# A change to a kernel

A Trainium2 kernel in Tile for eight cores. Each change is traced through the code before it is run; then its result is given, and at the end why.

## The inputs

From the reference program:

~~~python
D_MODEL = 2048
BATCH = 1
SEQ = 256
DEPTH = 1
CHUNK = 64
N_LEFT_CHUNKS = 8
BAND = (N_LEFT_CHUNKS + 1) * CHUNK
ATT_WIDTH = D_MODEL // 2
ATT_HEADS = 8
ATT_HEAD_DIM = ATT_WIDTH // ATT_HEADS
MAX_REL = 128
REL_SIZE = 2 * MAX_REL + 1
GRN_WIDTH = D_MODEL - ATT_WIDTH
GRN_HEADS = 8
GRN_KEY_DIM = GRN_WIDTH // GRN_HEADS
GRN_VAL_DIM = GRN_WIDTH // GRN_HEADS
MIX_WIDTH = ATT_WIDTH + GRN_WIDTH
IN_COLS = 3 * ATT_WIDTH + 4 * GRN_WIDTH
D_FF = -(-8 * D_MODEL // (3 * 256)) * 256
EPS = 1e-6
kernel_name = "hybrid_chunk_attn_hgrn2_block"
_drawn_inputs = setup_float32
def setup_float32(seed: int = 0) -> dict:
    key = jax.random.key(0)
    ks = jax.random.split(key, 16)
    f32 = jnp.float32
    x = jax.random.normal(ks[0], (BATCH, SEQ, D_MODEL), f32)
    norm1_gain = 1.0 + 0.02 * jax.random.normal(ks[1], (DEPTH, D_MODEL), f32)
    w_in = jax.random.normal(ks[2], (DEPTH, D_MODEL, IN_COLS), f32) * D_MODEL ** -0.5
    rel_bias = 0.1 * jax.random.normal(ks[3], (DEPTH, ATT_HEADS, REL_SIZE), f32)
    lower_bounds = 0.1 * jax.random.normal(ks[4], (DEPTH + 1, GRN_WIDTH), f32)
    grn_norm_gain = 1.0 + 0.02 * jax.random.normal(ks[5], (DEPTH, GRN_VAL_DIM), f32)
    attn_out_gain = 1.0 + 0.02 * jax.random.normal(ks[6], (DEPTH, ATT_WIDTH), f32)
    w_out = jax.random.normal(ks[7], (DEPTH, MIX_WIDTH, D_MODEL), f32) * MIX_WIDTH ** -0.5
    norm2_gain = 1.0 + 0.02 * jax.random.normal(ks[8], (DEPTH, D_MODEL), f32)
    w_gate = jax.random.normal(ks[9], (DEPTH, D_MODEL, D_FF), f32) * D_MODEL ** -0.5
    w_up = jax.random.normal(ks[10], (DEPTH, D_MODEL, D_FF), f32) * D_MODEL ** -0.5
    w_down = jax.random.normal(ks[11], (DEPTH, D_FF, D_MODEL), f32) * D_FF ** -0.5
    final_gain = 1.0 + 0.02 * jax.random.normal(ks[12], (D_MODEL,), f32)
    return {"x": x, "norm1_gain": norm1_gain, "w_in": w_in, "rel_bias": rel_bias,
            "lower_bounds": lower_bounds, "grn_norm_gain": grn_norm_gain,
            "attn_out_gain": attn_out_gain, "w_out": w_out, "norm2_gain": norm2_gain,
            "w_gate": w_gate, "w_up": w_up, "w_down": w_down, "final_gain": final_gain}
def setup_float32(seed=0):
    import zlib
    import numpy as np
    out = dict(_drawn_inputs(seed))
    spreads = {}
    factors = {'lower_bounds': 8.0,
     'grn_norm_gain': 6.814,
     'attn_out_gain': 4.566,
     'norm2_gain': 4.718,
     'final_gain': 2.903}
    for name, (base, spread) in spreads.items():
        noise = np.random.default_rng([zlib.crc32(name.encode()), seed]).standard_normal(out[name].shape)
        drawn = base * np.exp(spread * noise) if base else spread * noise
        out[name] = __import__('jax').numpy.asarray(drawn.astype(out[name].dtype))
    for name, factor in factors.items():
        out[name] = (out[name] * factor).astype(out[name].dtype)
    return out
def setup_inputs():
    return {k: jnp.asarray(v).astype(jnp.bfloat16) for k, v in setup_float32(0).items()}
~~~

## The kernel

This version passes the check below.

~~~python
import concourse.bass as bass
from concourse import mybir
BF = mybir.dt.bfloat16
F32 = mybir.dt.float32
U8 = mybir.dt.uint8
ACT = mybir.ActivationFunctionType
ALU = mybir.AluOpType
AXX = mybir.AxisListType.X
EPS = 1e-6
G8 = [list(range(8))]
A8 = ("core_a", "core_b", "hbm")
SCALE = 128 ** -0.5
SYNC = mybir.DependencyInfo(mybir.DependencyClass.Sync, mybir.DependencyReason.DATA)
def input_shard_spec():
    return {
        "rel_bias": (None, A8, None),
        "lower_bounds": (None, A8),
        "attn_out_gain": (None, A8),
        "w_out": (None, None, A8),
        "norm2_gain": (None, A8),
        "w_gate": (None, None, A8),
        "w_up": (None, None, A8),
        "w_down": (None, None, A8),
        "final_gain": (A8,),
    }
def kernel(tc, ins, outs):
    nc = tc.nc
    with tc.sbuf_pool(name="sb", bufs=1) as sb:
        with tc.manual_schedule():
            _body(tc, nc, ins, outs, sb)
def _body(tc, nc, ins, outs, sb):
    with tc.psum_pool(name="ps", bufs=1) as pp:
        _stages(tc, nc, ins, outs, sb, pp)
def _stages(tc, nc, ins, outs, sb, pp):
    turn = [0, 8]
    def bank(dt=F32, j=None):
        if j is None:
            j = 7 - turn[0] % turn[1]
            turn[0] += 1
        return pp.tile([128, 512 if dt == F32 else 1024], dt, name=f"bank{j}", tag=f"bank{j}")
    def T(name, shape, dt=BF, tag=None):
        return sb.tile(shape, dt, name=name, **({"tag": tag} if tag else {}))
    V, A, P, PE, SP = nc.vector, nc.scalar, nc.gpsimd, nc.tensor, nc.sync
    wm = T("wm", [128, 512])
    V.memset(wm[:].bitcast(F32), 0.0)
    def warm(n, wj=None):
        wb = bank(j=wj)
        for _ in range(n):
            PE.matmul(wb[:], lhsT=wm[:, 0:128], rhs=wm[:], start=True, stop=True)
    warm(5)
    inflight = []
    def load(out, in_, depth=4, after=(), eng=SP):
        i_ = eng.dma_start(out=out, in_=in_).ins
        deps = [d for d in after]
        if depth and len(inflight) >= depth:
            deps.append(inflight[-depth])
        for d in deps:
            tc.add_manual_dep(i_, d.name, SYNC, reason="load pacing")
        inflight.append(i_)
        return i_
    x = ins["x"][0]
    xs = T("xs", [128, 2, 2048])
    xsf = xs[:].rearrange("p h c -> p (h c)")
    xv = x.rearrange("(h p) c -> p h c", p=128)
    for c in range(4):
        load(xs[:, :, c * 512:(c + 1) * 512], xv[:, :, c * 512:(c + 1) * 512], depth=0)
    pid = SP.partition_id()
    par = pid % 2
    pr = pid // 2
    wv = ins["w_in"][0].rearrange("(k p) c -> p k c", p=128)
    winb = T("winb", [128, 3, 16, 256])
    win = [winb[:, r] for r in range(3)]
    wg_own = T("wgown", [128, 16, 128])
    tbase = [4096 - par * 1024, par * 1024, 5120 - par * 3072]
    qoff = [((pr + 3 - r) % 4) * 256 for r in range(3)]
    col = [SP.snap(tbase[r] + qoff[r]) for r in range(3)]
    gcol = SP.snap(pid * 128 + 6144)
    owncol = SP.snap(pid * 256)
    def load_win(r, k0, k1, **kw):
        load(win[r][:, k0:k1, :], wv[:, k0:k1, bass.ds(col[r], 256)], **kw)
    A.preload_act_table_set("natural_log_exp_and_others")
    g1r = T("g1r", [16, 128])
    A.dma_start(out=g1r[:], in_=ins["norm1_gain"][0].rearrange("(k p) -> k p", p=128))
    apid = A.partition_id()
    acol = A.snap((4096 - (apid % 2) * 1024) + ((apid // 2 + 3) % 4) * 256)
    for c in range(4):
        load(win[0][:, 4 * c:4 * c + 4, :], wv[:, 4 * c:4 * c + 4, bass.ds(acol, 256)], depth=0, eng=A)
    identf = T("identf", [128, 128], F32)
    P.memset(identf[:], 0.0)
    P.affine_select(out=identf[:], in_=identf[:], compare_op=ALU.not_equal, fill=1.0, base=0,
                    pattern=[[-1, 128]], channel_multiplier=1)
    ident = T("ident", [128, 128])
    V.tensor_copy(ident[:], identf[:])
    rext = nc.dram_tensor("rext", [512], BF)
    rb = ins["rel_bias"][0]
    P.dma_start(out=rext[0:257].rearrange("(o c) -> o c", o=1), in_=rb[0:1, 0:257])
    P.dma_start(out=rext[257:512].rearrange("(c o) -> c o", o=1), in_=rb[0:1, 256:257].broadcast_to([255, 1]))
    lbr = T("lbr", [128, 2])
    P.dma_start(out=lbr[:], in_=ins["lower_bounds"].rearrange("r p -> p r"))
    gn = T("gn", [128, 1])
    P.dma_start(out=gn[:], in_=ins["grn_norm_gain"].rearrange("o p -> p o"))
    ag = T("ag", [128, 1])
    P.dma_start(out=ag[:], in_=ins["attn_out_gain"].rearrange("o p -> p o"))
    g2 = T("g2", [128, 2])
    P.dma_start(out=g2[:], in_=ins["norm2_gain"][0].rearrange("(b p) -> p b", p=128))
    fg = T("fg", [128, 256])
    P.dma_start(out=fg[:], in_=ins["final_gain"][:].rearrange("(o c) -> o c", o=1).broadcast_to([128, 256]))
    anti = T("anti", [128, 128])
    P.memset(anti[:], 0.0)
    P.affine_select(out=anti[:], in_=anti[:], compare_op=ALU.not_equal, fill=1.0, base=-127,
                    pattern=[[1, 128]], channel_multiplier=1)
    cmf = T("cmf", [128, 128], F32)
    P.memset(cmf[:], 1.0)
    P.affine_select(out=cmf[:], in_=cmf[:], compare_op=ALU.is_ge, fill=0.0, base=0,
                    pattern=[[1, 128]], channel_multiplier=-1)
    ones = T("ones", [128, 128])
    V.memset(ones[:], 1.0)
    ones8 = T("ones8", [8, 128], F32)
    V.memset(ones8[:], 1.0)
    epsb = T("epsb", [128, 1], F32)
    V.memset(epsb[:], EPS)
    g1p = bank(BF)
    PE.transpose(g1p[:, 0:16], g1r[:], ident[0:16, 0:16])
    g1 = T("g1", [128, 16], F32)
    V.tensor_copy(g1[:], g1p[:, 0:16])
    sndb = T("sndb", [128, 3, 8, 256])
    rcvb = T("rcvb", [128, 3072], F32)
    snd = [sndb[:, 0], sndb[:, 1], sndb[:, 1]]
    rcv2 = [rcvb[:, 1024 * r:1024 * r + 1024].bitcast(BF).rearrange("p (s t) -> p s t", s=8) for r in range(2)]
    rcv = [rcv2[0], rcv2[1], rcv2[1]]
    for r in (0, 2):
        P.memset(snd[r].rearrange("p s t -> p (s t)").bitcast(F32), 0.0)
    hk = T("hk", [128, 2, 128])
    for b in range(2):
        src = rext[1 + 128 * b:1 + 128 * b + 128]
        P.dma_start(out=hk[:, b, :], in_=bass.AP(tensor=src.tensor, offset=src.offset, ap=[[1, 128], [1, 128]]))
    def rsqrt_mean(out, in_, n, tmp):
        p = out.shape[0]
        A.activation(tmp, in_, ACT.Ln, bias=epsb[0:p, :], scale=1.0 / n)
        A.activation(out, tmp, ACT.Exp, scale=-0.5)
    vpid = V.partition_id()
    vpr = vpid // 2
    vq = [V.snap(((vpr + 3 - r) % 4) * 2) for r in range(3)]
    vp0 = V.snap(((vpr + 1) % 4) * 2)
    xt = T("xt", [128, 16, 256])
    xo = T("xo", [128, 2, 2, 128], F32)
    junk = xo[:, 0].rearrange("p b t -> p (b t)").bitcast(BF)
    mx = [T(f"mx{h}", [128, 2, 128]) for h in range(2)]
    mall = [T(f"mall{h}", [128, 8, 2, 128]) for h in range(2)]
    sa = [T(f"sa{h}", [1, 128], F32) for h in range(2)]
    saall = [T(f"saall{h}", [8, 128], F32) for h in range(2)]
    x2g = [T(f"x2g{h}", [128, 2, 128]) for h in range(2)]
    h2b = T("h2b", [128, 2, 8, 2, 128])
    h2 = [h2b[:, h] for h in range(2)]
    sx = [T(f"sx{h}", [1, 128], F32) for h in range(2)]
    sxall = [T(f"sxall{h}", [8, 128], F32) for h in range(2)]
    sndf = sndb[:].rearrange("p r s t -> p (r s t)")
    ff = [sndf[:, 768 * h:768 * h + 768].rearrange("p (n t) -> p n t", n=6) for h in range(2)]
    gsb, slb, usb = [sndf[:, 1536 * i:1536 * i + 1536].bitcast(F32).rearrange("p (n t) -> p n t", n=6)
                     for i in (1, 2, 3)]
    falla = [T(f"falla{h}", [128, 8, 3, 128]) for h in range(2)]
    fallb = [T(f"fallb{h}", [128, 8, 2, 128]) for h in range(2)]
    fall5 = [mall[h][:].rearrange("p r s t -> p (r s t)")[:, 0:1152].rearrange("p (r t) -> p r t", r=9) for h in range(2)]
    fin = [T(f"fin{h}", [128, 128], F32) for h in range(2)]
    finall = [rcvb[:, 1024 * h:1024 * h + 1024].rearrange("p (r c) -> p r c", r=8) for h in range(2)]
    ssf = [T(f"ssf{h}", [128, 1], F32) for h in range(2)]
    ssall = [T(f"ssall{h}", [128, 8, 1], F32) for h in range(2)]
    wo = T("wo", [128, 16, 256])
    wov = ins["w_out"][0].rearrange("(k p) c -> p k c", p=128)
    wgu = T("wgu", [128, 16, 2, 704])
    gv = ins["w_gate"][0].rearrange("(k p) c -> p k c", p=128)
    uv = ins["w_up"][0].rearrange("(k p) c -> p k c", p=128)
    wl = xsf[:, 0:2048].rearrange("p (k c) -> p k c", k=16)
    wd = winb[:].rearrange("p r k c -> p (r k c)").rearrange("p (r b c) -> p r b c", r=8, b=6)
    dv = ins["w_down"][0].rearrange("(r q) c -> r q c", q=704)
    def load_gu(c0, c1, **kw):
        for c in range(c0, c1):
            load(wgu[:, 2 * c:2 * c + 2, 0, :], gv[:, 2 * c:2 * c + 2, :], **kw)
            load(wgu[:, 2 * c:2 * c + 2, 1, :], uv[:, 2 * c:2 * c + 2, :])
    shared = [t[:] for t in [rcvb] + mall + saall + [h2b] + sxall + ssall + falla + fallb]
    with tc.collective(replica_groups=G8, shared_outs=shared, sems=23) as cc:
        sems = list(cc.sems)
        def send(dst, src, pattern="R p f -> S p R f", a2a=False):
            s = sems.pop(0)
            kw = {"rearrange": pattern} if a2a else {"repeat": pattern}
            inc = cc.remote_dma_broadcast_einops(dst, src, remote_sem=s, **kw)
            return (s, inc, dst)
        def recv(tok):
            cc.wait_inc(tok[0], tok[1], acquire=[tok[2]])
        ss1 = T("ss1", [128, 2, 4], F32)
        pj = [None] * 3
        def proj(r, k0, k1):
            if k0 == 0:
                pj[r] = bank()
            for k in range(k0, k1):
                for b in range(2):
                    PE.matmul(pj[r][:, b * 256:(b + 1) * 256], lhsT=win[r][:, k, b * 128:(b + 1) * 128],
                              rhs=xt[:, k, :], start=(k == 0 and b == 0), stop=(k == 15), skip_group_check=True)
        for c in range(4):
            pt = bank(BF)
            ptv = pt[:].rearrange("p (k h t) -> p k h t", k=4, h=2)
            for k in range(4):
                for h in range(2):
                    cc_ = (4 * c + k) * 128
                    PE.transpose(ptv[:, k, h, :], xs[:, h, cc_:cc_ + 128], ident[:])
            V.tensor_tensor(xt[:, 4 * c:4 * c + 2, :], pt[:, 0:512].rearrange("p (k t) -> p k t", k=2),
                            g1[:, 4 * c:4 * c + 2].unsqueeze(2).broadcast_to([128, 2, 256]), op=ALU.mult)
            for k in (2, 3):
                A.activation(xt[:, 4 * c + k, :], pt[:, 256 * k:256 * k + 256], ACT.Copy,
                             scale=g1[:, 4 * c + k:4 * c + k + 1])
        for c in range(4):
            for h in range(2):
                A.activation(junk, xs[:, h, c * 512:(c + 1) * 512], ACT.Square, accum_out=ss1[:, h, c:c + 1])
        proj(0, 0, 16)
        def evac(r, rb_=None):
            src = pj[r][:].rearrange("p (b t) -> p b t", b=2)
            dst = snd[r][:, bass.ds(vq[r], 2), :]
            if rb_ is None:
                return V.tensor_copy(dst, src)
            return V.tensor_tensor(dst, src, rb_[:].unsqueeze(1).broadcast_to([128, 2, 256]), op=ALU.mult)
        for c in range(4):
            load_win(1, 4 * c, 4 * c + 4)
        for c in range(2):
            load_win(2, 4 * c, 4 * c + 4)
        e0 = evac(0)
        a0 = send(rcv[0], snd[0], "R p S f -> S p R f", a2a=True)
        for c in range(2, 4):
            load_win(2, 4 * c, 4 * c + 4, after=[e0.ins] if c == 2 else [])
        mq = T("mq", [1, 128])
        V.memset(mq[:], 0.0)
        V.memset(mq[:, 0:64], 1.0)
        mk = T("mk", [1, 128])
        V.memset(mk[:], 0.0)
        V.memset(mk[:, 64:128], -1e30)
        cm = T("cm", [128, 256], U8)
        for h in range(2):
            V.tensor_copy(cm[:, 128 * h:128 * h + 128], cmf[:])
            V.memset(cm[0:64, 128 * h + 64:128 * h + 128], 0)
        cmask = T("cmask", [128, 256], F32)
        V.memset(cmask[:], 1.0)
        for c in range(4):
            V.memset(cmask[:, 64 * c:64 * c + 1], 0.0)
        at = T("at", [128, 2, 128])
        V.memset(at[:], 0.0)
        load_wg = lambda c, **kw: load(wg_own[:, 4 * c:4 * c + 4, :], wv[:, 4 * c:4 * c + 4, bass.ds(gcol, 128)], **kw)
        proj(1, 0, 16)
        for c in range(4):
            load_wg(c)
        xown_s = T("xown_s", [128, 2, 256])
        load(xown_s[:], xv[:, :, bass.ds(owncol, 256)])
        load_wo = lambda c, **kw: load(wo[:, 4 * c:4 * c + 4, :], wov[:, 4 * c:4 * c + 4, :], **kw)
        for c in (2, 3, 0):
            load_wo(c)
        s1 = T("s1", [128, 2], F32)
        V.tensor_reduce(s1[:], ss1[:], axis=AXX, op=ALU.add)
        rs1 = T("rs1", [128, 2], F32)
        s1t = T("s1t", [128, 2], F32)
        rsqrt_mean(rs1[:], s1[:], 2048, s1t[:])
        lbe = T("lbe", [128, 4], F32)
        V.tensor_tensor(lbe[:, 0:1], lbr[:, 1:2], lbr[:, 0:1], op=ALU.subtract)
        A.activation(lbe[:, 0:1], lbe[:, 0:1], ACT.Exp)
        V.tensor_scalar(lbe[:, 0:1], lbe[:, 0:1], 1.0, None, op0=ALU.add)
        V.reciprocal(lbe[:, 1:2], lbe[:, 0:1])
        V.tensor_scalar(lbe[:, 2:3], lbe[:, 1:2], -1.0, 1.0, op0=ALU.mult, op1=ALU.add)
        gnf = T("gnf", [128, 1], F32)
        V.tensor_copy(gnf[:], gn[:])
        agf = T("agf", [128, 1], F32)
        V.tensor_copy(agf[:], ag[:])
        g2f = T("g2f", [128, 2], F32)
        V.tensor_copy(g2f[:], g2[:])
        rbp = bank()
        for h in range(2):
            PE.matmul(rbp[:, h * 128:(h + 1) * 128], lhsT=rs1[:, h:h + 1].broadcast_to([128, 128]),
                      rhs=identf[:], start=True, stop=True)
        rbc = T("rbc", [128, 256], F32)
        A.copy(rbc[:], rbp[:, 0:256])
        rbs = T("rbs", [128, 256], F32)
        A.activation(rbs[:], rbp[:, 0:256], ACT.Copy, scale=SCALE ** 0.5)
        proj(2, 0, 16)
        f32t = lambda i: xsf[:, 512 * i:512 * i + 512].bitcast(F32)
        fs, ft, kt, lf, qs, enb, qf = [f32t(i) for i in range(7)]
        fq, qr = [sndf[:, 4096 + 1024 * i:5120 + 1024 * i].bitcast(F32).rearrange("p (s t) -> p s t", s=2) for i in range(2)]
        recv(a0)
        def raw(i):
            V.tensor_tensor(qr[:, i, :], rcv[0][:, bass.ds(vp0 + i, 1), :].rearrange("p o t -> p (o t)"), rbc[:], op=ALU.mult)
            V.tensor_scalar(fq[:, i, :], qr[:, i, :], -40.0, None, op0=ALU.max)
        raw(0)
        evac(1, rbs)
        raw(1)
        A.activation(fs, fq[:, 0, :], ACT.Exp, scale=-1.0)
        A.activation(fs, fs, ACT.Ln, bias=1.0)
        A.activation(fs, fs, ACT.Exp, scale=-1.0)
        V.tensor_scalar(ft, fs, lbe[:, 2:3], lbe[:, 1:2], op0=ALU.mult, op1=ALU.add)
        A.activation(lf, ft, ACT.Ln)
        A.activation(qs, fq[:, 1, :], ACT.Exp, scale=-1.0)
        A.activation(qs, qs, ACT.Ln, bias=1.0)
        A.activation(qs, qs, ACT.Exp, scale=-1.0)
        P.tensor_scalar(kt, ft, -1.0, 1.0, op0=ALU.mult, op1=ALU.add)
        P.tensor_tensor(qf, qr[:, 1, :], qs, op=ALU.mult)
        bt = T("bt", [128, 256], F32)
        V.tensor_tensor_scan(bt[:], cmask[:], lf, 0.0, op0=ALU.mult, op1=ALU.add)
        eb = T("eb", [128, 256], F32)
        A.activation(enb, bt[:], ACT.Exp, scale=-1.0)
        A.activation(eb[:], bt[:], ACT.Exp)
        e2 = evac(2)
        a12 = send(rcv[1], snd[1], "R p S f -> S p R f", a2a=True)
        load_wo(1, after=[e2.ins])
        load_gu(0, 1)
        load(wgu[:, 2:4, 0, :], gv[:, 2:4, :])
        turn[0], turn[1] = 0, 6
        gp = bank()
        for k in range(16):
            PE.matmul(gp[:, 0:256], lhsT=wg_own[:, k, :], rhs=xt[:, k, :], start=(k == 0), stop=(k == 15))
        epid = PE.partition_id()
        pp1 = [PE.snap(((epid // 2 + 2) % 4) * 2 + i) for i in range(2)]
        pp2 = [PE.snap(((epid // 2 + 3) % 4) * 2 + i) for i in range(2)]
        kd = T("kd", [128, 256])
        V.tensor_tensor(kd[:], kt, enb, op=ALU.mult)
        qd = T("qd", [128, 256])
        V.tensor_tensor(qd[:], qf, eb[:], op=ALU.mult)
        kl = T("kl", [128, 256])
        ebl = eb[:].rearrange("p (c t) -> p c t", c=4)[:, :, 63:64]
        V.tensor_tensor(kl[:].rearrange("p (c t) -> p c t", c=4), kd[:].rearrange("p (c t) -> p c t", c=4),
                        ebl.broadcast_to([128, 4, 64]), op=ALU.mult)
        aps = bank()
        for h in range(2):
            PE.matmul(aps[:, h * 128:(h + 1) * 128], lhsT=kd[:, h * 128:(h + 1) * 128], rhs=qd[:, h * 128:(h + 1) * 128],
                      start=True, stop=True)
        klp = bank(BF)
        for h in range(2):
            PE.transpose(klp[:, h * 128:(h + 1) * 128], kl[:, h * 128:(h + 1) * 128], ident[:])
        gr = T("gr", [128, 256], F32)
        gc = T("gc", [128, 256], F32)
        gsg = T("gsg", [128, 256], F32)
        sg = T("sg", [128, 256], F32)
        V.tensor_tensor(gr[:], gp[:, 0:256], rbc[:], op=ALU.mult)
        V.tensor_scalar(gc[:], gr[:], -40.0, None, op0=ALU.max)
        klt = T("klt", [128, 2, 128])
        V.tensor_copy(klt[:].rearrange("p h k -> p (h k)"), klp[:, 0:256])
        for h in range(2):
            V.copy_predicated(at[:, h, :], cm[:, 128 * h:128 * h + 128], aps[:, 128 * h:128 * h + 128])
        A.activation(gsg[:], gc[:], ACT.Exp, scale=-1.0)
        A.activation(gsg[:], gsg[:], ACT.Ln, bias=1.0)
        scs, nms = [], []
        for h in range(2):
            sc = bank()
            for kb in range(h + 1):
                o = sc[:, kb * 128:(kb + 1) * 128]
                PE.matmul(o, lhsT=hk[:, h - kb, :], rhs=anti[:], start=(kb == 0), stop=False, skip_group_check=True)
                if kb == h:
                    PE.matmul(o, lhsT=mq[:], rhs=mk[:], start=False, stop=False, skip_group_check=True)
            scs.append(sc)
        warm(2, wj=1)
        recv(a12)
        vtp = bank(BF)
        vt = T("vt", [128, 2, 2, 128])
        vtv = vtp[:, 0:512].rearrange("p (a b c) -> p a b c", a=2, b=2)
        vi, va = vt[:, 0], vt[:, 1]
        part = lambda q, b: rcv[1][:, bass.ds(q, 1), b * 128:(b + 1) * 128].rearrange("p o t -> p (o t)")
        def values(h):
            for i in range(2):
                PE.transpose(vtv[:, i, h, :], part(pp2[i], h), ident[:])
        def values_c(h):
            A.activation(vt[:, :, h, :], vtv[:, :, h, :], ACT.Copy, scale=rs1[:, h:h + 1])
        def scores(h):
            for kb in range(h + 1):
                PE.matmul(scs[h][:, kb * 128:(kb + 1) * 128], lhsT=part(pp1[0], h), rhs=part(pp1[1], kb),
                          start=False, stop=True, skip_group_check=True)
            nm = T(f"nm{h}", [128, 1], F32)
            V.tensor_reduce(nm[:], scs[h][:, 0:128 * (h + 1)], axis=AXX, op=ALU.max, negate=True)
            nms.append(nm)
        values(0)
        values_c(0)
        A.activation(gsg[:], gsg[:], ACT.Exp, scale=-1.0)
        for h in range(2):
            hs = slice(128 * h, 128 * h + 128)
            P.tensor_tensor(sg[:, hs], gr[:, hs], gsg[:, hs], op=ALU.mult)
        scores(0)
        scores(1)
        values(1)
        pe_, rsum, rinv, pbs, pts = [], [], [], [], []
        for h in range(2):
            nk = 128 * (h + 1)
            pe_.append(T(f"pe{h}", [128, nk], F32))
            rsum.append(T(f"rsum{h}", [128, 1], F32))
            rinv.append(T(f"rinv{h}", [128, 1], F32))
            pbs.append(T(f"pb{h}", [128, nk]))
            pts.append(T(f"pt{h}", [128, nk]))
        def softexp(h):
            A.activation(pe_[h][:], scs[h][:, 0:128 * (h + 1)], ACT.Exp, bias=nms[h][:], accum_out=rsum[h][:])
        def softnorm(h):
            V.reciprocal(rinv[h][:], rsum[h][:])
            V.tensor_scalar(pbs[h][:], pe_[h][:], rinv[h][:], None, op0=ALU.mult)
        def soft_t(h):
            ptp = bank(BF, 0)
            for kb in range(h + 1):
                PE.transpose(ptp[:, kb * 128:(kb + 1) * 128], pbs[h][:, kb * 128:(kb + 1) * 128], ident[:])
            return ptp
        def soft_c(h, ptp):
            A.copy(pts[h][:], ptp[:, 0:128 * (h + 1)])
        softexp(0)
        values_c(1)
        softexp(1)
        up = [bank() for _ in range(2)]
        ub = lambda c: up[c % 2][:, (c // 2) * 128:(c // 2) * 128 + 128]
        def chunk_u(c):
            lo = 64 * (c % 2)
            PE.matmul(ub(c), lhsT=klt[lo:lo + 64, c // 2, :], rhs=vi[lo:lo + 64, c // 2, :],
                      start=True, stop=True)
        chunk_u(0)
        chunk_u(1)
        warm(1, wj=1)
        stb = [T(f"stb{c}", [128, 128]) for c in range(3)]
        stf0 = T("stf0", [128, 128], F32)
        stf1 = T("stf1", [128, 128], F32)
        sts = [None] + stb
        sqa = [T(f"sqa{h}", [128, 128]) for h in range(2)]
        sqo = [T(f"sqo{h}", [128, 128]) for h in range(2)]
        osg = [T(f"osg{h}", [128, 128], F32) for h in range(2)]
        rso = [T(f"rso{h}", [128, 128], F32) for h in range(2)]
        rst = [T(f"rst{h}", [128, 128], F32) for h in range(2)]
        V.tensor_copy(stb[0][:], ub(0))
        softnorm(0)
        V.tensor_copy(stf0[:], ub(0))
        a_sa, a_mx = [], []
        def states():
            chunk_u(2)
            V.scalar_tensor_tensor(stf1[:], in0=stf0[:], scalar=eb[:, 127:128], in1=ub(1), op0=ALU.mult, op1=ALU.add)
            V.scalar_tensor_tensor(stb[2][:], in0=stf1[:], scalar=eb[:, 191:192], in1=ub(2), op0=ALU.mult, op1=ALU.add)
            V.tensor_copy(stb[1][:], stf1[:])
        def mix(h):
            o = bank()
            PE.matmul(o[:, 0:128], lhsT=vi[:, h, :], rhs=at[:, h, :], start=True, stop=False)
            if h == 0:
                PE.matmul(o[:, 64:128], lhsT=sts[1][:], rhs=qd[:, 64:128], start=False, stop=True)
            else:
                PE.matmul(o[:, 0:64], lhsT=sts[2][:], rhs=qd[:, 128:192], start=False, stop=False)
                PE.matmul(o[:, 64:128], lhsT=sts[3][:], rhs=qd[:, 192:256], start=False, stop=True)
            A.activation(sqo[h][:], o[:, 0:128], ACT.Square)
            V.tensor_tensor(osg[h][:], o[:, 0:128], sg[:, h * 128:(h + 1) * 128], op=ALU.mult)
            if h == 0:
                states()
            ptp = soft_t(h)
            soft_c(h, ptp)
            if h == 0:
                warm(1, wj=1)
            sso = bank()
            PE.matmul(sso[:, 0:128], lhsT=ones[:], rhs=sqo[h][:], start=True, stop=True)
            rsqrt_mean(rso[h][:], sso[:, 0:128], 128, rst[h][:])
            oa = bank()
            for kb in range(h + 1):
                PE.matmul(oa[:, 0:128], lhsT=va[:, kb, :], rhs=pts[h][:, kb * 128:(kb + 1) * 128],
                          start=(kb == 0), stop=(kb == h))
            V.tensor_scalar(mx[h][:, 0, :], oa[:, 0:128], agf[:], None, op0=ALU.mult)
            A.activation(sqa[h][:], oa[:, 0:128], ACT.Square)
            V.scalar_tensor_tensor(mx[h][:, 1, :], in0=osg[h][:], scalar=gnf[:], in1=rso[h][:],
                                       op0=ALU.mult, op1=ALU.mult)
            a_mx.append(send(mall[h][:].rearrange("p r a t -> p r (a t)"), mx[h][:].rearrange("p a t -> p (a t)")))
            if h == 0:
                softnorm(1)
            warm(1, wj=1)
            o = bank()
            PE.matmul(o[0:1, 0:128], lhsT=ones[:, 0:1], rhs=sqa[h][:], start=True, stop=True)
            m = V.tensor_copy(sa[h][:], o[0:1, 0:128])
            a_sa.append(send(saall[h][:], sa[h][:], "R p f -> S (R p) f"))
            return m
        m0 = mix(0)
        m1 = mix(1)
        pxo = bank(BF, 0)
        for h in range(2):
            for b in range(2):
                PE.transpose(pxo[:, (2 * h + b) * 128:(2 * h + b + 1) * 128],
                             xown_s[:, h, b * 128:(b + 1) * 128], ident[:])
        warm(2, wj=1)
        A.copy(xo[:].rearrange("p a b t -> p (a b t)"), pxo[:, 0:512])
        gu = [(c, s_) for c in range(8) for s_ in (0, 1)]
        def load_gu2(n, **kw):
            for _ in range(n):
                c, s_ = gu.pop(0)
                load(wgu[:, 2 * c:2 * c + 2, s_, :], (gv, uv)[s_][:, 2 * c:2 * c + 2, :], **kw)
                kw.pop("after", None)
        gu.pop(0), gu.pop(0), gu.pop(0)
        load_gu2(2, after=[m1.ins])
        x2b, a_h2, a_sx, rrs = [], [], [], []
        sqx = [T(f"sqx{h}", [128, 2, 128]) for h in range(2)]
        def sum_x2(h, j):
            ssx = bank(j=j)
            for b in range(2):
                PE.matmul(ssx[0:1, 0:128], lhsT=ones[:, 0:1], rhs=sqx[h][:, b, :], start=(b == 0), stop=(b == 1))
            V.tensor_copy(sx[h][:], ssx[0:1, 0:128])
            a_sx.append(send(sxall[h][:], sx[h][:], "R p f -> S (R p) f"))
        for h in range(2):
            jb = 5 * h
            recv(a_sa[h])
            rp = bank(j=jb)
            PE.matmul(rp[:, 0:128], lhsT=ones8[:], rhs=saall[h][:], start=True, stop=True)
            ra = T(f"ra{h}", [128, 128], F32)
            rat = T(f"rat{h}", [128, 128], F32)
            rag = T(f"rag{h}", [128, 2, 128], F32, tag="rag")
            rsqrt_mean(ra[:], rp[:, 0:128], 1024, rat[:])
            for b in range(2):
                A.activation(rag[:, b, :], ra[:], ACT.Copy, scale=g2f[:, b:b + 1])
            recv(a_mx[h])
            yv = [bank(j=jb + 1 + s_)[:, 0:256].rearrange("p (b t) -> p b t", b=2) for s_ in range(2)]
            for s_ in (1, 0):
                for b in range(2):
                    for r in range(8):
                        PE.matmul(yv[s_][:, b, :], lhsT=wo[:, 8 * s_ + r, b * 128:(b + 1) * 128],
                                  rhs=mall[h][:, r, s_, :], start=(r == 0), stop=(r == 7))
                if s_ == 1:
                    rr = T(f"rr{h}", [128, 2, 128], F32, tag="rr")
                    V.tensor_tensor(rr[:], yv[1], xo[:, h], op=ALU.add)
                    rrg = T(f"rrg{h}", [128, 2, 128], F32, tag="rrg")
                    V.tensor_tensor(rrg[:], rr[:], g2f[:].unsqueeze(2).broadcast_to([128, 2, 128]), op=ALU.mult)
            tag_ = T(f"tag{h}", [128, 2, 128], F32, tag="tag")
            V.tensor_tensor(tag_[:], yv[0], rag[:], op=ALU.mult)
            xg = V.tensor_tensor(x2g[h][:], tag_[:], rrg[:], op=ALU.add)
            a_h2.append(send(h2[h].rearrange("p r a t -> p r (a t)"), x2g[h][:].rearrange("p a t -> p (a t)")))
            ta = T(f"ta{h}", [128, 2, 128], F32, tag="ta")
            V.tensor_tensor(ta[:], yv[0], ra[:].unsqueeze(1).broadcast_to([128, 2, 128]), op=ALU.mult)
            x2 = T(f"x2{h}", [128, 2, 128])
            V.tensor_tensor(x2[:], ta[:], rr[:], op=ALU.add)
            load_gu2(len(gu) if h else 1, after=[xg.ins])
            A.activation(sqx[h][:], x2[:], ACT.Square)
            x2b.append(x2)
            if h == 1:
                sum_x2(0, 5)
                warm(2, wj=4)
        r2s = [T(f"r2{h}", [128, 128], F32) for h in range(2)]
        r2t = T("r2t", [128, 128], F32)
        def rstd2(h):
            recv(a_sx[h])
            rp = bank()
            PE.matmul(rp[:, 0:128], lhsT=ones8[:], rhs=sxall[h][:], start=True, stop=True)
            rsqrt_mean(r2s[h][:], rp[:, 0:128], 2048, r2t[:])
        def glu_parts(h, j):
            c, n0, n1 = 128 * h, 0, 128
            if j == 5:
                gp_, up_, n1 = bk[5][0:64, c:c + 128], bk[5][64:128, c:c + 128], 64
            else:
                gp_, up_ = bk[j][:, c:c + 128], bk[j][:, 256 + c:384 + c]
            return (gp_, up_, r2s[h][0:n1, :]) + tuple(t_[0:n1, j, :] for t_ in (gsb, slb, usb))
        def glu_in(h, j):
            gp_, up_, rb_, gs, sl, us = glu_parts(h, j)
            V.tensor_tensor(gs, gp_, rb_, op=ALU.mult)
            A.activation(sl, gs, ACT.Silu)
            V.tensor_tensor(us, up_, rb_, op=ALU.mult)
        def glu_out(h, j):
            gp_, up_, rb_, gs, sl, us = glu_parts(h, j)
            last = V.tensor_tensor(ff[h][0:64 if j == 5 else 128, j, :], us, sl, op=ALU.mult)
            if j == 2:
                a_fa.append(send(falla[h][:].rearrange("p r a t -> p r (a t)"), ff[h][:, 0:3, :].rearrange("p a t -> p (a t)")))
            if j == 4:
                a_fb.append(send(fallb[h][:].rearrange("p r a t -> p r (a t)"), ff[h][:, 3:5, :].rearrange("p a t -> p (a t)")))
            if j == 5:
                a_f5.append([send(fall5[h][64 * b:64 * b + 64, 1 - b:9 - b, :], ff[h][0:64, 5, :]) for b in range(2)])
            return last
        def wcol(i, k):
            if i == 10:
                return wl[:, k, :]
            return wgu[:, k, i % 2, 128 * (i // 2):128 * (i // 2) + 128]
        a_fa, a_fb, a_f5 = [], [], []
        turn[1] = 2
        bk = [bank(j=j) for j in range(5)]
        def up_mm(i, k, h):
            c = (i % 2) * 256 + 128 * h
            PE.matmul(bk[i // 2][:, c:c + 128], lhsT=wcol(i, k), rhs=h2b[:, h, k // 2, k % 2, :],
                      start=(k == 0 and i % 2 == 0 and h == 0), stop=(k == 15), skip_group_check=True)
        KB, KE = 8, 14
        for k0, k1 in ((0, 6), (6, 8)):
            for h in range(2):
                if k0 == 0:
                    recv(a_h2[h])
                for k in range(k0, k1):
                    for i in range(10):
                        up_mm(i, k, h)
                    if h == 1 and k == 1:
                        sum_x2(1, 5)
        bk.append(bank(j=5))
        for c in range(8):
            V.tensor_copy(wl[:, 2 * c:2 * c + 2, :].rearrange("p k (s f) -> p k s f", s=2),
                          wgu[:, 2 * c:2 * c + 2, :, 640:704])
        def load_wd(r, **kw):
            load(wd[:, r, 0:5, :], dv[r, 0:640, :].rearrange("(b p) c -> p b c", p=128), **kw)
        for r in range(6):
            load_wd(r)
        for h in range(2):
            rstd2(h)
        A.preload_act_table_set("silu_and_others")
        for k in range(KB, KE):
            for i in range(10):
                up_mm(i, k, 0)
        for j in range(6):
            for i in ((10,) if j == 5 else (2 * j, 2 * j + 1)):
                for k in range(0 if j == 5 else KE, 16):
                    up_mm(i, k, 0)
            glu_in(0, j)
            if j > 0:
                last = glu_out(0, j - 1)
            if j == 4:
                for r in (6, 7):
                    load_wd(r, after=[last.ins] if r == 6 else [])
                for b in range(2):
                    load(wd[64 * b:64 * b + 64, 0:4, 5, :],
                         dv[:, 640:704, :].rearrange("(a b) p c -> b p a c", b=2)[b])
        glu_out(0, 5)
        for j in range(6):
            for i in ((10,) if j == 5 else (2 * j, 2 * j + 1)):
                for k in range(0 if j == 5 else KB, 16):
                    up_mm(i, k, 1)
            glu_in(1, j)
            glu_out(1, j)
        A.preload_act_table_set("natural_log_exp_and_others")
        for h in range(2):
            yd = bank()
            o = yd[:, 0:256]
            for b in range(2):
                PE.matmul(yd[:, b * 128:(b + 1) * 128], lhsT=x2b[h][:, b, :], rhs=ident[:], start=(b == 0), stop=False,
                          skip_group_check=True)
            def down(r, b):
                if b == 5:
                    l, w_ = fall5[h][:, 2 * r + 1, :], wd[:, r, 5, :]
                else:
                    l, w_ = (falla[h][:, r, b, :] if b < 3 else fallb[h][:, r, b - 3, :]), wd[:, r, b, :]
                PE.matmul(o, lhsT=l, rhs=w_, start=False, stop=(r == 3 and b == 5), skip_group_check=True)
            recv(a_fa[h])
            if h == 0:
                recv(a_fb[h])
                for r in range(8):
                    for b in range(5):
                        down(r, b)
            else:
                for r in range(8):
                    for b in range(3):
                        down(r, b)
                recv(a_fb[h])
                for r in range(8):
                    for b in range(3, 5):
                        down(r, b)
            for tok in a_f5[h]:
                recv(tok)
            for r in range(4):
                down(r, 5)
            jk = T(f"jk{h}", [128, 256], F32, tag="jk")
            A.activation(jk[:], o, ACT.Square, accum_out=ssf[h][:])
            V.tensor_tensor(fin[h][:].bitcast(BF), o, fg[:], op=ALU.mult)
            a_ss = send(ssall[h][:].rearrange("p r o -> p r o"), ssf[h][:])
            parts = ((0, 128),) if h == 0 else ((0, 64), (64, 128))
            a_fin = [send(finall[h][p0:p1], fin[h][p0:p1, :]) for p0, p1 in parts]
            recv(a_ss)
            sf = T(f"sf{h}", [128, 1], F32)
            V.tensor_reduce(sf[:], ssall[h][:].rearrange("p r o -> p (r o)"), axis=AXX, op=ALU.add)
            rf = T(f"rf{h}", [128, 1], F32)
            rft = T(f"rft{h}", [128, 1], F32)
            rsqrt_mean(rf[:], sf[:], 2048, rft[:])
            yo_ = xs[:, h, :].rearrange("p (r c) -> p r c", r=8)
            for (p0, p1), tok in zip(parts, a_fin):
                recv(tok)
                A.activation(yo_[p0:p1, 6:8, :], finall[h][p0:p1, 6:8, :].bitcast(BF), ACT.Copy, scale=rf[p0:p1, :])
                V.tensor_scalar(yo_[p0:p1, 0:6, :], finall[h][p0:p1, 0:6, :].bitcast(BF), rf[p0:p1, :], None, op0=ALU.mult)
                SP.dma_start(out=outs[0][0, h * 128 + p0:h * 128 + p1, :], in_=xs[p0:p1, h, :])
~~~

## The check

Each version is built for the chip and then run in the instruction-level simulator with its race detector on. The run must end, and the outputs must be finite and agree with the reference within bounds. A version can fail by a data race, a semaphore race, a deadlock, NaN or inf, wrong values, a read of memory that it has not written, or a refusal by the build. The simulator fills memory that was never written with NaN and refuses most reads of bytes that still belong to an earlier tile. Tile gives a tile its slot at its first write; tiles of one tag take their slots in the order in which the code first writes them, while other ready work may be reordered; a deadlock over slots is found when the kernel is built.

## Change 1, to the kernel above

~~~diff
--- before.py
+++ after.py
@@ -311,6 +311,21 @@
         gp = bank()
         for k in range(16):
             PE.matmul(gp[:, 0:256], lhsT=wg_own[:, k, :], rhs=xt[:, k, :], start=(k == 0), stop=(k == 15))
+        pxo = bank(BF, 0)
+        for h in range(2):
+            for b in range(2):
+                PE.transpose(pxo[:, (2 * h + b) * 128:(2 * h + b + 1) * 128],
+                             xown_s[:, h, b * 128:(b + 1) * 128], ident[:])
+        A.copy(xo[:].rearrange("p a b t -> p (a b t)"), pxo[:, 0:512])
+        scs, nms = [], []
+        for h in range(2):
+            sc = bank()
+            for kb in range(h + 1):
+                o = sc[:, kb * 128:(kb + 1) * 128]
+                PE.matmul(o, lhsT=hk[:, h - kb, :], rhs=anti[:], start=(kb == 0), stop=False, skip_group_check=True)
+                if kb == h:
+                    PE.matmul(o, lhsT=mq[:], rhs=mk[:], start=False, stop=False, skip_group_check=True)
+            scs.append(sc)
         epid = PE.partition_id()
         pp1 = [PE.snap(((epid // 2 + 2) % 4) * 2 + i) for i in range(2)]
         pp2 = [PE.snap(((epid // 2 + 3) % 4) * 2 + i) for i in range(2)]
@@ -341,16 +356,6 @@
             V.copy_predicated(at[:, h, :], cm[:, 128 * h:128 * h + 128], aps[:, 128 * h:128 * h + 128])
         A.activation(gsg[:], gc[:], ACT.Exp, scale=-1.0)
         A.activation(gsg[:], gsg[:], ACT.Ln, bias=1.0)
-        scs, nms = [], []
-        for h in range(2):
-            sc = bank()
-            for kb in range(h + 1):
-                o = sc[:, kb * 128:(kb + 1) * 128]
-                PE.matmul(o, lhsT=hk[:, h - kb, :], rhs=anti[:], start=(kb == 0), stop=False, skip_group_check=True)
-                if kb == h:
-                    PE.matmul(o, lhsT=mq[:], rhs=mk[:], start=False, stop=False, skip_group_check=True)
-            scs.append(sc)
-        warm(2, wj=1)
         recv(a12)
         vtp = bank(BF)
         vt = T("vt", [128, 2, 2, 128])
@@ -371,10 +376,6 @@
             nms.append(nm)
         values(0)
         values_c(0)
-        A.activation(gsg[:], gsg[:], ACT.Exp, scale=-1.0)
-        for h in range(2):
-            hs = slice(128 * h, 128 * h + 128)
-            P.tensor_tensor(sg[:, hs], gr[:, hs], gsg[:, hs], op=ALU.mult)
         scores(0)
         scores(1)
         values(1)
@@ -399,8 +400,12 @@
         def soft_c(h, ptp):
             A.copy(pts[h][:], ptp[:, 0:128 * (h + 1)])
         softexp(0)
+        A.activation(gsg[:], gsg[:], ACT.Exp, scale=-1.0)
+        for h in range(2):
+            hs = slice(128 * h, 128 * h + 128)
+            P.tensor_tensor(sg[:, hs], gr[:, hs], gsg[:, hs], op=ALU.mult)
         values_c(1)
-        softexp(1)
+        warm(1, wj=1)
         up = [bank() for _ in range(2)]
         ub = lambda c: up[c % 2][:, (c // 2) * 128:(c // 2) * 128 + 128]
         def chunk_u(c):
@@ -409,7 +414,7 @@
                       start=True, stop=True)
         chunk_u(0)
         chunk_u(1)
-        warm(1, wj=1)
+        warm(2, wj=1)
         stb = [T(f"stb{c}", [128, 128]) for c in range(3)]
         stf0 = T("stf0", [128, 128], F32)
         stf1 = T("stf1", [128, 128], F32)
@@ -423,13 +428,9 @@
         softnorm(0)
         V.tensor_copy(stf0[:], ub(0))
         a_sa, a_mx = [], []
-        def states():
-            chunk_u(2)
-            V.scalar_tensor_tensor(stf1[:], in0=stf0[:], scalar=eb[:, 127:128], in1=ub(1), op0=ALU.mult, op1=ALU.add)
-            V.scalar_tensor_tensor(stb[2][:], in0=stf1[:], scalar=eb[:, 191:192], in1=ub(2), op0=ALU.mult, op1=ALU.add)
-            V.tensor_copy(stb[1][:], stf1[:])
-        def mix(h):
-            o = bank()
+        oas, ogs = [None] * 2, [None] * 2
+        def rec_out(h):
+            o = bank(j=4 + h)
             PE.matmul(o[:, 0:128], lhsT=vi[:, h, :], rhs=at[:, h, :], start=True, stop=False)
             if h == 0:
                 PE.matmul(o[:, 64:128], lhsT=sts[1][:], rhs=qd[:, 64:128], start=False, stop=True)
@@ -438,41 +439,53 @@
                 PE.matmul(o[:, 64:128], lhsT=sts[3][:], rhs=qd[:, 192:256], start=False, stop=True)
             A.activation(sqo[h][:], o[:, 0:128], ACT.Square)
             V.tensor_tensor(osg[h][:], o[:, 0:128], sg[:, h * 128:(h + 1) * 128], op=ALU.mult)
-            if h == 0:
-                states()
-            ptp = soft_t(h)
-            soft_c(h, ptp)
-            if h == 0:
-                warm(1, wj=1)
-            sso = bank()
+        def rec_sum(h):
+            sso = bank(j=(3, 6)[h])
             PE.matmul(sso[:, 0:128], lhsT=ones[:], rhs=sqo[h][:], start=True, stop=True)
             rsqrt_mean(rso[h][:], sso[:, 0:128], 128, rst[h][:])
-            oa = bank()
+        def att_out(h):
+            oa = bank(j=(2, 4)[h])
             for kb in range(h + 1):
                 PE.matmul(oa[:, 0:128], lhsT=va[:, kb, :], rhs=pts[h][:, kb * 128:(kb + 1) * 128],
                           start=(kb == 0), stop=(kb == h))
             V.tensor_scalar(mx[h][:, 0, :], oa[:, 0:128], agf[:], None, op0=ALU.mult)
-            A.activation(sqa[h][:], oa[:, 0:128], ACT.Square)
+            oas[h] = oa
+        def att_sq(h):
+            A.activation(sqa[h][:], oas[h][:, 0:128], ACT.Square)
+        def mix_send(h):
             V.scalar_tensor_tensor(mx[h][:, 1, :], in0=osg[h][:], scalar=gnf[:], in1=rso[h][:],
-                                       op0=ALU.mult, op1=ALU.mult)
+                                   op0=ALU.mult, op1=ALU.mult)
             a_mx.append(send(mall[h][:].rearrange("p r a t -> p r (a t)"), mx[h][:].rearrange("p a t -> p (a t)")))
-            if h == 0:
-                softnorm(1)
-            warm(1, wj=1)
-            o = bank()
+        def sum_send(h):
+            o = bank(j=(7, 3)[h])
             PE.matmul(o[0:1, 0:128], lhsT=ones[:, 0:1], rhs=sqa[h][:], start=True, stop=True)
             m = V.tensor_copy(sa[h][:], o[0:1, 0:128])
             a_sa.append(send(saall[h][:], sa[h][:], "R p f -> S (R p) f"))
             return m
-        m0 = mix(0)
-        m1 = mix(1)
-        pxo = bank(BF, 0)
-        for h in range(2):
-            for b in range(2):
-                PE.transpose(pxo[:, (2 * h + b) * 128:(2 * h + b + 1) * 128],
-                             xown_s[:, h, b * 128:(b + 1) * 128], ident[:])
+        rec_out(0)
+        warm(1, wj=1)
+        soft_c(0, soft_t(0))
+        V.scalar_tensor_tensor(stf1[:], in0=stf0[:], scalar=eb[:, 127:128], in1=ub(1), op0=ALU.mult, op1=ALU.add)
+        rec_sum(0)
+        softexp(1)
+        chunk_u(2)
+        att_out(0)
+        V.scalar_tensor_tensor(stb[2][:], in0=stf1[:], scalar=eb[:, 191:192], in1=ub(2), op0=ALU.mult, op1=ALU.add)
+        mix_send(0)
+        V.tensor_copy(stb[1][:], stf1[:])
+        softnorm(1)
+        att_sq(0)
+        warm(1, wj=1)
+        rec_out(1)
+        sum_send(0)
+        soft_c(1, soft_t(1))
+        rec_sum(1)
+        warm(1, wj=1)
+        att_out(1)
+        att_sq(1)
+        mix_send(1)
         warm(2, wj=1)
-        A.copy(xo[:].rearrange("p a b t -> p (a b t)"), pxo[:, 0:512])
+        m1 = sum_send(1)
         gu = [(c, s_) for c in range(8) for s_ in (0, 1)]
         def load_gu2(n, **kw):
             for _ in range(n):
~~~

### Trace

1. The hunks in order.
 - H1 adds after the `gp` matmuls: `pxo = bank(BF, 0)`, four transposes of `xown_s`, `A.copy` into `xo`, and the score-bias matmuls that draw `sc` twice from the rotation.
 - H2 removes the old `scs` block and a `warm(2, wj=1)`.
 - H3 removes the last `gsg` Exp and the two `sg` products.
 - H4 puts these after `softexp(0)`, and replaces `softexp(1)` there with `warm(1, wj=1)`.
 - H5 makes the next warm two matmuls.
 - H6 and H7 split `mix`/`states` into `rec_out`, `rec_sum`, `att_out`, `att_sq`, `mix_send`, `sum_send`, with fixed banks: 4/5, 3/6, 2/4 and 7/3. They write out the call order and drop the old `pxo` place.

2. Bank rotation before the reset, from `j = 7 - turn[0] % turn[1]` with modulus 8: warm 7, `g1p` 6, `pt` 5, 4, 3, 2, `pj[0]` 1, `pj[1]` 0, `rbp` 7, `pj[2]` 6. After `turn[0], turn[1] = 0, 6`: `gp` 7, `sc0` 6, `sc1` 5, `aps` 4, `klp` 3, `vtp` 2, `up` 7 and 6. Eight draws; no other rotating draw occurs until `turn[1] = 2`.

3. Does a new tile take a bank whose last reader comes later in code? Each tag has one slot, so this could be a cycle.
 - Bank 0: `pj[1]` is read by `evac(1, rbs)`, before `pxo`. `pxo` is read by its `A.copy`, before `soft_t(0)`; `soft_c(0)` precedes `soft_t(1)`; `soft_c(1)` precedes `rp` of h=0.
 - Bank 6: `pj[2]` is read by `e2 = evac(2)`, before `sc0`. `sc0` is read by the `nm0` reduce and `softexp(0)`, both before `chunk_u(1)` writes `up[1]`. `ub(1)` is read only by the `stf1` line, before `rec_sum(1)`.
 - Bank 5: `sc1` is last read by the moved `softexp(1)`, which stands before `rec_out(1)`. `rec_out(1)` has its `sqo` and `osg` readers before `rp` of h=1.
 - Bank 7: `gp` is read by `gr`; `up[0]` is last read by the `stb[2]` line, before `sum_send(0)`.

4. Remaining banks. Bank 4: `aps` is read by `copy_predicated`, then `rec_out(0)`, whose `sqo[0]` and `osg[0]` reads precede `att_out(1)`, then `warm(2, wj=4)`. Bank 3: `klp` is read by the `klt` copy; then `rec_sum(0)`, read by `rsqrt_mean`; then `sum_send(1)`. Bank 2: `vtp` is last read by `values_c(1)`, before `att_out(0)`; `oas[0]` is read by the `mx` line and by `att_sq(0)`, before h=0 takes banks 1 and 2. Bank 1 holds warm tiles only, after `pj[0]` was read by `e0`. No backward reader exists.

5. Accumulation bits. `sc0` and `sc1` stay open from the bias matmuls to `scores`. Would another `start=True` clear them in between? Matmuls in that interval go to banks 4 (`aps`), 3 (`klp`) and 2 (`values(0)`). None is in 6 or 5. Within `sc1`, `start=(kb == 0)` clears the bank once and columns 128:256 overwrite, as the Trainium skill's PSUM page describes for groups on disjoint columns. Bits are intact.

6. `chunk_u(2)` uses `start=True` in bank 7 beside `ub(0)`. `ub(0)` is one finished matmul and both its readers, `stb[0]` and `stf0`, are in code before it; a cleared bit leaves data alone. `ub(2)` sits in columns 128:256.

7. Row tiles. `chunk_u(0)` has rows 0-63 and `chunk_u(1)` rows 64-127. The PSUM page says unsynchronised writes from different row tiles of one tiling mode into one bank and quadrant collide. They land in banks 7 and 6. `chunk_u(2)` has `lo = 0` and returns to 7, the same row tile. In bank 6 the earlier writes of `sc0` are separated from `chunk_u(1)` by reads on ACT and VectorE; in bank 7 `sum_send(0)` follows the read of `ub(2)`. The K=1 `mq` matmul follows a K=128 one in the same bank, in unchanged order within the block, and later writes there are K=128 with operands from the receive. Nothing pairs two half-array tiles in one bank.

8. Engine queues in the new order, for a wait cycle.
 - PE: values(0), scores(0), scores(1), values(1), warm, chunk_u 0 and 1, warm, rec_out(0), warm, soft_t(0), rec_sum(0), chunk_u(2), att_out(0), warm, rec_out(1), sum_send(0), soft_t(1), rec_sum(1), warm, att_out(1), warm, sum_send(1).
 - ACT: softexp(0), gsg Exp, values_c(1), sqo[0], soft_c(0), the rso[0] pair, softexp(1), att_sq(0), sqo[1], soft_c(1), the rso[1] pair, att_sq(1).
 - VectorE: nm0, nm1, stb[0], softnorm(0), stf0, osg[0], stf1, mx[0] first half, stb[2], mx[0] second half, stb[1], softnorm(1), osg[1], sa[0], and so on.

9. Trips through them. `chunk_u(1)` waits for `softexp(0)`, which waits for nm0, which waits for scores(0): all earlier. `soft_t(0)` waits for softnorm(0), which is behind stb[0] and so behind chunk_u(0): earlier. `osg[0]` waits for `sg`, from GpSimd after the gsg Exp, which ACT issues before sqo[0]. `rec_out(1)` waits for softexp(1), behind rso[0], behind rec_sum(0): earlier on PE. It also waits for stb[1] and stb[2], behind att_out(0) and chunk_u(2): earlier. `sum_send(0)` waits for att_sq(0), behind softexp(1). `soft_t(1)` waits for softnorm(1). Every edge points backward in code order, so a cycle cannot form.

10. Is each operand written before its read? `rec_out(0)` reads `sts[1]`, which is `stb[0]`; `rec_out(1)` reads `stb[1]` and `stb[2]`, both written above that call. `chunk_u(2)` reads `vi[:, 1]`, written by `values_c(1)`. `hk`, `anti`, `mq`, `mk` are set far above the moved block. `oas[h]` is set in `att_out(h)` before `att_sq(h)`. `nms` is defined before `scores`.

11. The early `pxo`. `xown_s` is loaded after the four `load_wg` calls, before the `after=[e2.ins]` load; its pacing dependency is an earlier DMA. Its SP queue position does not need the new PE work. `xo` shares bytes with `junk`, which the Square activations write much earlier; `A.copy` comes later on ACT and Tile records the write after write. No later write hits `xo` before `rr` reads it. `pxo` is BF, 512 columns written and read; ACT reads PSUM legally.

12. Sends: `a_mx[0]`, `a_sa[0]`, `a_mx[1]`, `a_sa[1]`, the same order and so the same semaphores; the total of 23 pops is unchanged. `mx[0]` has both halves written before its send. `recv(a12)` still precedes `values` and `scores`. `m1` is still the `sa[1]` copy for `load_gu2`; `m0` has no other user. With `turn[0]` at 8, the later draws are 7, 6, 7, 6; the `yv` tiles of h=1 there have been read before `rstd2`.

13. GpSimd operands of `sg` are all SBUF. Arithmetic is the same expressions as in the old `mix`, with both halves using their own `h`. SBUF gains no tile.

14. Weighing: no fault is found. The riskiest access is `chunk_u(1)` into bank 6, now formerly `sc0`, together with `rec_out(1)` into bank 5 after the delayed `softexp(1)`. The first is closed by `softexp(0)` before it, the second by the `softexp(1)` line standing ahead of `rec_out(1)`. The forecast is a pass.

Verdict before the run: it passes the check (chance of passing: 91 in 100).

### Result

The version passed the check.

## Why change 1 passed

A near version deadlocked:

~~~text
concourse.bass_interp.DeadlockException: Deadlock detected!
Tile bank5_566 (needed by I-567, InstMatmult from kernel.py::434) is waiting for a slot of tag 'bank5' (without tag= or offset=, a tile's tag is its name) of pool 'ps' (bufs=1); all of that tag's slots are held by bank5_478.
If the tiles on a line above must be live at the same time, raise bufs= for their tag or give some of them another tag.
Core 0, ins I-568, InstMatmult from kernel.py::436 deadlocked waiting for instruction I-567, InstMatmult from kernel.py::434 to start in instruction I-568
[cut]
~~~

From that version to this one:

~~~diff
--- before.py
+++ after.py
@@ -431,5 +431,5 @@
         oas, ogs = [None] * 2, [None] * 2
         def rec_out(h):
-            o = bank()
+            o = bank(j=4 + h)
             PE.matmul(o[:, 0:128], lhsT=vi[:, h, :], rhs=at[:, h, :], start=True, stop=False)
             if h == 0:
@@ -441,9 +441,9 @@
             V.tensor_tensor(osg[h][:], o[:, 0:128], sg[:, h * 128:(h + 1) * 128], op=ALU.mult)
         def rec_sum(h):
-            sso = bank()
+            sso = bank(j=(3, 6)[h])
             PE.matmul(sso[:, 0:128], lhsT=ones[:], rhs=sqo[h][:], start=True, stop=True)
             rsqrt_mean(rso[h][:], sso[:, 0:128], 128, rst[h][:])
         def att_out(h):
-            oa = bank()
+            oa = bank(j=(2, 4)[h])
             for kb in range(h + 1):
                 PE.matmul(oa[:, 0:128], lhsT=va[:, kb, :], rhs=pts[h][:, kb * 128:(kb + 1) * 128],
@@ -458,5 +458,5 @@
             a_mx.append(send(mall[h][:].rearrange("p r a t -> p r (a t)"), mx[h][:].rearrange("p a t -> p (a t)")))
         def sum_send(h):
-            o = bank()
+            o = bank(j=(7, 3)[h])
             PE.matmul(o[0:1, 0:128], lhsT=ones[:, 0:1], rhs=sqa[h][:], start=True, stop=True)
             m = V.tensor_copy(sa[h][:], o[0:1, 0:128])
~~~

The riskiest place is bank 5, which holds `sc1` until `softexp(1)`. The change moves that exponential behind `rec_out(0)` and `rec_sum(0)`. After `turn[0], turn[1] = 0, 6` the draws are `gp` 7, `sc0` 6, `sc1` 5, `aps` 4, `klp` 3, `vtp` 2, `up` 7 and 6, so a ninth draw gives 5.

In the near version `rec_out(0)` made it. The message names `bank5_566`, needed by I-567, with the slot held by `bank5_478`. By the draw order the holder is `sc1`, the only earlier draw of 5 since the reset; the message does not name it. I-567 waits for `softexp(1)`, and ACT meets that only after the Square of `rec_out(0)`, which needs I-567's bank. The message's second pair, I-568 behind I-567, is the PE queue.

`o = bank(j=4 + h)` puts `rec_out(0)` on bank 4, whose `aps` was already read by `copy_predicated`, and `rec_out(1)` on 5 after `softexp(1)`. `sso = bank(j=(3, 6)[h])` matters too: left rotating, `rec_sum(0)` would draw 5 (not run).

In the kernel before the change the ninth draw also gave 5, but that was `klp`, read by the `klt` copy, and `softexp(1)` preceded `mix(0)`.

The rule, from code and message: with `bufs=1` and the engine queues in code order, a bank's last reader must not stand on its queue behind anything that the bank's next writer feeds.

The trace in hindsight. The forecast was right. Steps 3 and 4 decided it, with 8 and 9: step 3 ties bank 5 to "the moved `softexp(1)`, which stands before `rec_out(1)`", and step 4 gives bank 4 its readers.

Step 4 is false in "Bank 1 holds warm tiles only": `yv[0]` of h=0 and `bk[1]` use bank 1 later, as the step half says itself. Step 7 is false in "later writes there are K=128": bank 6 next gets `chunk_u(1)` with 64 rows, and bank 5 later gets `rp` with `ones8`, 8 rows. Reads stand between in banks 5 and 6, and the warm tiles just ahead of `yv[0]` in bank 1 have no reader, so neither slip alters the verdict.

The eight draws and 23 sends recount correctly. The pass settles the slot order, when the kernel is built; it settles nothing about row tiles on the chip.

To carry over. When a change moves a PSUM tile's last reader later while banks come from a rotation of single-slot tags, list the draws by number and check that each bank's next writer, and everything that writer feeds on the reader's queue, comes after that reader.
